# S5 output path: chunk-major y matmuls, on-chip transposes of the gated activations, a shifted state buffer and permuted SSM channels

A Trainium2 kernel in raw Bass, reviewed for correctness before it was run.

## The reference

~~~python
import math
import jax, jax.numpy as jnp
from jax import lax
import numpy as np
D_MODEL = 2048
BATCH = 1
SEQ = 256
DEPTH = 1
CHUNK = 64
RET_WIDTH = D_MODEL // 2
RET_HEADS = 8
RET_HEAD_DIM = RET_WIDTH // RET_HEADS
SSM_WIDTH = D_MODEL - RET_WIDTH
SSM_GROUP = 16
SSM_GROUPS = SSM_WIDTH // SSM_GROUP
SSM_STATE = 64
D_FF = -(-8 * D_MODEL // (3 * 256)) * 256
IN_WIDTH = 4 * RET_WIDTH + SSM_WIDTH
ROPE_BASE = 10000.0
EPS = 1e-6
kernel_name = "hybrid_retention_s5_block"
def rmsnorm(x, g):
    xf = x.astype(jnp.float32)
    y = xf * lax.rsqrt(jnp.mean(xf * xf, axis=-1, keepdims=True) + EPS) * g.astype(jnp.float32)
    return y.astype(x.dtype)
def rope(x, pos):
    dh = x.shape[-1]
    half = dh // 2
    freqs = ROPE_BASE ** (-jnp.arange(half, dtype=jnp.float32) / half)
    ang = pos[:, None] * freqs[None, :]
    cos = jnp.cos(ang)[None, :, None, :]
    sin = jnp.sin(ang)[None, :, None, :]
    xf = x.astype(jnp.float32)
    x1, x2 = xf[..., :half], xf[..., half:]
    return jnp.concatenate([x1 * cos - x2 * sin, x2 * cos + x1 * sin], axis=-1)
def retention_group(q, k, v, g, gn_gain):
    b, s, h, dk = q.shape
    n_chunks = s // CHUNK
    hh = jnp.arange(h, dtype=jnp.float32)
    log_g = jnp.log1p(-(2.0 ** (-5.0 - hh)))
    q = q.reshape(b, n_chunks, CHUNK, h, dk)
    k = k.reshape(b, n_chunks, CHUNK, h, dk) * (dk ** -0.5)
    v = v.astype(jnp.float32).reshape(b, n_chunks, CHUNK, h, dk)
    idx = jnp.arange(CHUNK, dtype=jnp.float32)
    dist = jnp.abs(idx[:, None] - idx[None, :])
    intra_decay = jnp.exp(log_g[:, None, None] * dist)
    scores = jnp.einsum('bnqhd,bnkhd->bnhqk', q, k) * intra_decay
    intra = jnp.einsum('bnhqk,bnkhe->bnqhe', scores, v)
    k_dec = jnp.exp(log_g[None, :] * (CHUNK - 1 - idx)[:, None])
    kv = jnp.einsum('bnchd,bnche->nbhde', k * k_dec[..., None], v)
    chunk_dec = jnp.exp(log_g * CHUNK)[:, None, None]
    def step(state, kv_i):
        return state * chunk_dec + kv_i, state
    _, state_prev = lax.scan(step, jnp.zeros_like(kv[0]), kv)
    q_dec = jnp.exp(log_g[None, :] * (idx + 1.0)[:, None])
    inter = jnp.einsum('bnchd,nbhde->bnche', q * q_dec[..., None], state_prev)
    out = (intra + inter).reshape(b, s, h, dk)
    mu = jnp.mean(out, axis=-1, keepdims=True)
    var = jnp.mean(jnp.square(out - mu), axis=-1, keepdims=True)
    out = ((out - mu) * lax.rsqrt(var + EPS)).reshape(b, s, h * dk) * gn_gain.astype(jnp.float32)
    return jax.nn.silu(g.astype(jnp.float32)) * out
def s5_group(u, a_re, a_im, log_dt, b_re, b_im, c_re, c_im, d_skip, w_glu, b_glu, out_gain):
    b, s, _ = u.shape
    f32 = jnp.float32
    uf = u.astype(f32).reshape(b, s, SSM_GROUPS, SSM_GROUP)
    lam = lax.complex(a_re.astype(f32), a_im.astype(f32))
    dt = jnp.exp(log_dt.astype(f32))[:, None]
    lam_bar = jnp.exp(lam * dt)
    b_c = lax.complex(b_re.astype(f32), b_im.astype(f32))
    b_bar = ((lam_bar - 1.0) / lam)[..., None] * b_c
    bu = lax.complex(jnp.einsum('gpc,bsgc->bsgp', jnp.real(b_bar), uf),
                     jnp.einsum('gpc,bsgc->bsgp', jnp.imag(b_bar), uf))
    a = jnp.broadcast_to(lam_bar, bu.shape)
    def combine(left, right):
        a_l, b_l = left
        a_r, b_r = right
        return a_r * a_l, a_r * b_l + b_r
    _, states = lax.associative_scan(combine, (a, bu), axis=1)
    y = (jnp.einsum('gcp,bsgp->bsgc', c_re.astype(f32), jnp.real(states))
         - jnp.einsum('gcp,bsgp->bsgc', c_im.astype(f32), jnp.imag(states)))
    y = (y + d_skip.astype(f32).reshape(SSM_GROUPS, SSM_GROUP) * uf).reshape(b, s, SSM_WIDTH)
    y1 = jax.nn.gelu(y)
    y = y1 * jax.nn.sigmoid(y1 @ w_glu.astype(f32) + b_glu.astype(f32))
    return rmsnorm(y, out_gain)
def setup_inputs(seed: int = 0) -> dict:
    key = jax.random.key(seed)
    ks = jax.random.split(key, 24)
    f32 = jnp.float32
    L = DEPTH
    def nrm(k, shape, scale):
        return jax.random.normal(k, shape, f32) * scale
    def gain(k, shape):
        return 1.0 + 0.02 * jax.random.normal(k, shape, f32)
    n = jnp.arange(SSM_STATE, dtype=f32)
    return {
        "x": nrm(ks[0], (BATCH, SEQ, D_MODEL), 1.0),
        "norm_mix_g": gain(ks[1], (L, D_MODEL)),
        "w_in": nrm(ks[2], (L, D_MODEL, IN_WIDTH), D_MODEL ** -0.5),
        "ret_gn_g": gain(ks[3], (L, RET_WIDTH)),
        "ssm_a_re": -0.5 + 0.01 * nrm(ks[4], (L, SSM_GROUPS, SSM_STATE), 1.0),
        "ssm_a_im": math.pi * n + 0.01 * nrm(ks[5], (L, SSM_GROUPS, SSM_STATE), 1.0),
        "ssm_log_dt": jax.random.uniform(ks[6], (L, SSM_GROUPS), f32, math.log(1e-3), math.log(1e-1)),
        "ssm_b_re": nrm(ks[7], (L, SSM_GROUPS, SSM_STATE, SSM_GROUP), (2 * SSM_GROUP) ** -0.5),
        "ssm_b_im": nrm(ks[8], (L, SSM_GROUPS, SSM_STATE, SSM_GROUP), (2 * SSM_GROUP) ** -0.5),
        "ssm_c_re": nrm(ks[9], (L, SSM_GROUPS, SSM_GROUP, SSM_STATE), (2 * SSM_STATE) ** -0.5),
        "ssm_c_im": nrm(ks[10], (L, SSM_GROUPS, SSM_GROUP, SSM_STATE), (2 * SSM_STATE) ** -0.5),
        "ssm_d": nrm(ks[11], (L, SSM_WIDTH), 1.0),
        "ssm_w_glu": nrm(ks[12], (L, SSM_WIDTH, SSM_WIDTH), SSM_WIDTH ** -0.5),
        "ssm_b_glu": nrm(ks[13], (L, SSM_WIDTH), 0.01),
        "ssm_out_g": gain(ks[14], (L, SSM_WIDTH)),
        "w_out": nrm(ks[15], (L, D_MODEL, D_MODEL), D_MODEL ** -0.5),
        "norm_ffn_g": gain(ks[16], (L, D_MODEL)),
        "w_gate": nrm(ks[17], (L, D_MODEL, D_FF), D_MODEL ** -0.5),
        "w_up": nrm(ks[18], (L, D_MODEL, D_FF), D_MODEL ** -0.5),
        "w_down": nrm(ks[19], (L, D_FF, D_MODEL), D_FF ** -0.5),
        "norm_final_g": gain(ks[20], (D_MODEL,)),
    }
def reference(x, norm_mix_g, w_in, ret_gn_g, ssm_a_re, ssm_a_im, ssm_log_dt, ssm_b_re, ssm_b_im,
              ssm_c_re, ssm_c_im, ssm_d, ssm_w_glu, ssm_b_glu, ssm_out_g, w_out, norm_ffn_g,
              w_gate, w_up, w_down, norm_final_g):
    b, s, _ = x.shape
    pos = jnp.arange(s, dtype=jnp.float32)
    R = RET_WIDTH
    for l in range(DEPTH):
        h = rmsnorm(x, norm_mix_g[l])
        proj = h @ w_in[l]
        q = rope(proj[..., 0:R].reshape(b, s, RET_HEADS, RET_HEAD_DIM), pos)
        k = rope(proj[..., R:2 * R].reshape(b, s, RET_HEADS, RET_HEAD_DIM), pos)
        v = proj[..., 2 * R:3 * R].reshape(b, s, RET_HEADS, RET_HEAD_DIM)
        g = proj[..., 3 * R:4 * R]
        u = proj[..., 4 * R:]
        y_ret = retention_group(q, k, v, g, ret_gn_g[l])
        y_ssm = s5_group(u, ssm_a_re[l], ssm_a_im[l], ssm_log_dt[l], ssm_b_re[l], ssm_b_im[l],
                         ssm_c_re[l], ssm_c_im[l], ssm_d[l], ssm_w_glu[l], ssm_b_glu[l], ssm_out_g[l])
        mix = jnp.concatenate([y_ret, y_ssm.astype(jnp.float32)], axis=-1).astype(x.dtype)
        x = x + mix @ w_out[l]
        h = rmsnorm(x, norm_ffn_g[l])
        x = x + (jax.nn.silu(h @ w_gate[l]) * (h @ w_up[l])) @ w_down[l]
    return rmsnorm(x, norm_final_g)
_drawn_inputs = setup_inputs
def setup_inputs(seed=0):
    import zlib
    import numpy as np
    out = dict(_drawn_inputs(seed))
    spreads = {}
    factors = {'norm_mix_g': 2.801,
     'ret_gn_g': 54.652,
     'ssm_a_re': 200.0,
     'ssm_b_glu': 45.616,
     'ssm_out_g': 100.96,
     'norm_ffn_g': 18.974,
     'norm_final_g': 23.685,
     'ssm_a_im': 44.008,
     'ssm_log_dt': 45.848,
     'ssm_b_re': 61.48,
     'ssm_b_im': 60.192,
     'ssm_c_re': 60.696,
     'ssm_c_im': 61.384}
    for name, (base, spread) in spreads.items():
        noise = np.random.default_rng([zlib.crc32(name.encode()), seed]).standard_normal(out[name].shape)
        drawn = base * np.exp(spread * noise) if base else spread * noise
        out[name] = __import__('jax').numpy.asarray(drawn.astype(out[name].dtype))
    for name, factor in factors.items():
        out[name] = (out[name] * factor).astype(out[name].dtype)
    return out
~~~

## The kernel before

This version passed the check below.

Parts that the change does not touch are left out, as marked.

~~~python
from contextlib import ExitStack
import numpy as np
import concourse.bass as bass
from concourse import mybir
P = 128
D_MODEL = 2048
SEQ = 256
TOK = SEQ // P
CHUNK = 64
HEADS = 8
HEAD_DIM = 128
RET_W = D_MODEL // 2
GROUPS, STATE, CH = 64, 64, 16
D_FF = -(-8 * D_MODEL // (3 * 256)) * 256
IN_W = 5 * RET_W
KB = D_MODEL // P
NCOL = 512
EPS = 1e-6
LOC, NCH = 8, 32
KPAD = 2 * LOC - 1
RAW = 4
SPL = 4
CK = 2 * NCOL
GRP = KB // 2
IN_COLS = [8, 9, 4, 5, 0, 2, 1, 3, 6, 7]
N_IN = len(IN_COLS) * GRP
N_GLU = 8
N_OUT = 16
# ... lines 29 to 32 left out
FG = D_FF // NCOL
LOOP0 = FFN0 + 2 * GRP
TURN = 3 * GRP
# ... lines 36 to 38 left out
ALU = mybir.AluOpType
ACT = mybir.ActivationFunctionType
V_MIX, V_FFN, V_BGLU, V_OUTG, V_RETG, V_SGN = 0, 16, 32, 40, 48, 56
N_VEC = 58
BG = 8
NB = GROUPS // BG
HALF = GROUPS // 2
HB = NB // 2
YBUF = 3
PARAM_AT = 9
U_TR = (12, 21)
CL_AT = (17, 19, 22, 25, 28, 31, 34, 37)
TAB_AT = (16, 19, 25, 28, 31, 34, 37, 40)
V_AT = tuple(t + 5 for t in TAB_AT)
SCAN_AT = tuple(41 + 4 * k // 5 for k in range(NCH - 2))
QK_AT = tuple(GRP * (gi + 1) + 3 for gi in (4, 5, 6, 7))
QK_TR = (45, 53, 65, 69)
SCORE_AT = (58, 58, 61, 62, 72, 72, 75, 76)
DECAY_AT = (62, 62, 65, 66, 76, 76, 79, 80)
DECAY_LOAD = (55, 55, 65, 66, 70, 71, 80, 81)
HEAD_AT = (61, 62, 65, 66, 75, 76, 78, 79)
STATS_AT = (67, 71, 81, 83)
NORM_AT = (79, 85)
RET_TR = (83, 85)
Y_AT = (64, 65, 67, 68, 70, 71, 73, 74)
Y_STORE, Y_LOAD, Y1T_AT = (75, 81), (77, 82), (80, 84)
GLU_ORDER = ((0, 0), (1, 0), (0, 1), (1, 1), (2, 0), (2, 1), (3, 0), (3, 1))
GLU_END = (3, 4, 6, 8)
SIDE_FIRST = (GLU0 + 3, GLU0 + 4)
SIDE_FIRST_LOW = (CL_AT[0], CL_AT[1], GLU0 + 4)
WARM = 4
def build(nc, A, out):
    ctx = ExitStack()
    def sb(name, shape, dt=F32):
        return ctx.enter_context(nc.sbuf_tensor(name, shape, dt))
    def overlay(*layers):
        made, size = {}, 0
        for layer in layers:
            with ExitStack() as scope:
                for name, shape, dt in layer:
                    made[name] = scope.enter_context(nc.sbuf_tensor(name, shape, dt))
# ... lines 80 to 82 left out
    def sem(name):
        return ctx.enter_context(nc.semaphore(name))
    with ctx:
# ... lines 86 to 105 left out
            [("v", [P, TOK, RET_W], F32), ("sg", [P, TOK, RET_W], F32)],
            [("below_uT", [P, TOK, RET_W], F32), ("uT", [P, 8, SEQ], F32)],
            [("x_tok", [P, TOK, D_MODEL], F32)],
            [("g_final", [P, D_MODEL], F32)],
        )
        v, sg, uT, x_tok, g_final = (m[k] for k in ("v", "sg", "uT", "x_tok", "g_final"))
        m = overlay(
            [("bc", [P, 4, GROUPS, CH], F32), ("bb", [P, GROUPS + 1, CH], F32), ("bbx", [P, GROUPS, CH], F32),
             ("pr", [P, LOC + 1, GROUPS], F32), ("pi", [P, LOC + 1, GROUPS], F32)],
            [("u_loc2", [P, GROUPS, NCH], F32), ("y1", [P, GROUPS, NCH], F32), ("qs", [P, TOK, NCOL], F32),
             ("qr", [P, TOK, NCOL], F32), ("rot", [P, TOK, NCOL], F32)],
            [("zT", [P, 8, SEQ], F32), ("sqT", [P, 8, SEQ], F32), ("y1T", [P, 8, SEQ], F32)],
            [("x_gain", [P, TOK, D_MODEL], F32)],
        )
        bc, bb, bbx, pr, pi = (m[k] for k in ("bc", "bb", "bbx", "pr", "pi"))
        u_loc2, y1, qs, qr, rot, zT, sqT, y1T, x_gain = (
            m[k] for k in ("u_loc2", "y1", "qs", "qr", "rot", "zT", "sqT", "y1T", "x_gain"))
        m = overlay(
            [("cl", [P, 2, BG, LOC + 1, CH], F32), ("cl_t", [P, BG, LOC + 1, CH], F32),
# ... lines 125 to 155 left out
        ss4 = sb("ss4", [P, 2, 4, TOK])
        rstd = sb("rstd", [P, 5, TOK])
        bn = sb("bn", [P, 2 * HEADS, 6])
        mv = sb("mv", [P, 2 * HEADS, 2])
        rv = sb("rv", [P, 2 * HEADS])
        rret = sb("rret", [P, 2 * HEADS])
        ps = ctx.enter_context(nc.psum_tensor("ps", [P, 8, NCOL], F32))
        R_MIX, R_SSM, R_FFN, R_FIN = range(4)
        u_dram = nc.dram_tensor("u_scratch", (RET_W, SEQ), F32, kind="Internal").ap()
        y_dram = nc.dram_tensor("y_scratch", (RET_W, SEQ), F32, kind="Internal").ap()
        k_dram = nc.dram_tensor("k_scratch", (GROUPS, CH, KPAD * CH), F32, kind="Internal").ap()
        c_dram = nc.dram_tensor("c_scratch", (P, GROUPS, P), F32, kind="Internal").ap()
        d_raw = [sem(f"d_raw{i}") for i in range(RAW)]
        d_xT = [sem(f"d_xT{i}") for i in range(KB // 2)]
        d_uTst = [sem(f"d_uTst{i}") for i in range(2)]
        d_u = [sem(f"d_u{i}") for i in range(2)]
        d_xtok = [sem(f"d_xtok{i}") for i in range(TOK)]
        d_bc = [sem(f"d_bc{i}") for i in range(2)]
        d_swap = [sem(f"d_swap{i}") for i in range(2)]
        d_y1st = [sem(f"d_y1st{i}") for i in range(2)]
        d_y1T = [sem(f"d_y1T{i}") for i in range(2)]
        d_dec = [sem(f"d_dec{i}") for i in range(2)]
        d_mt = [sem(f"d_mt{i}") for i in range(YBUF)]
        d_mt_pool = [sem(f"d_mt_pool{i}") for i in range(YBUF)]
        d_clst = [sem(f"d_clst{i}") for i in range(2)]
        d_clr = [sem(f"d_clr{i}") for i in range(YBUF)]
        d_kst = [sem(f"d_kst{i}") for i in range(2)]
        d_vec, d_par, d_rope, d_dsk, d_ident, d_u2, d_xres, d_gfin, d_out = (sem(n) for n in (
            "d_vec", "d_par", "d_rope", "d_dsk", "d_ident", "d_u2", "d_xres", "d_gfin", "d_out"))
        names = (
            "high_done low_done pe_done xh_ready xl_ready proj_free dve_step pool_step scanA_done scanB_done "
            "const_ready warm_ready table_ready c_ready ss_ready rstd_mix_ready rstd_ssm_ready rstd_ffn_ready rstd_fin_ready dt_ready trig_in_ready "
            "trig_ready pow_ready bb_ready uT_mm u_copied cl_ready wb_ready tab_mm wbT_ready "
            "kpsum_free kst_ready signs_ready v_mm v_free mul_ready qr_ready qk_mm qk_free score_mm sT_ready head_mm out_free "
            "bn_ready rret_ready ret_ready retT_mm ret_hi ret_lo y_mm y1_ready y1T_hi_ready y1T_lo_ready sig_ready "
            "zT_ready sqT_ready ssm_hi ssm_lo ssq_mm ssq_ready cols_added last_added h2_mm h2_hi h2_lo x2_sq silu_ready ff_ready "
            "ffT_mm ffT_hi_ready ffT_lo_ready fin_sq gain_done fin_ready fin1_ready"
        ).split()
        S = {n: sem(n) for n in names}
        block = ctx.enter_context(nc.Block())
        def in_col(n):
            return IN_COLS[n // GRP]
        def chunk_source(n):
            if n < GLU0:
# ... lines 200 to 229 left out
        kst_w = kst[:].rearrange("p u h (d c) -> p u h d c", c=CH)
        def state_groups(b, x):
            g = BG * (b % HB)
            return state[:, b // HB, x, :, g:g + BG]
        def load_y_tables(eng, b, rows, signals):
            if b >= YBUF:
                eng.wait_ge(S["y_mm"], b - YBUF + 1)
            for i in rows:
                eng.dma_start(y_tab[i * CH:(i + 1) * CH, b % YBUF, 0],
                              k_dram[s5_group(b), :, i * CH:i * CH + P].rearrange("g c w -> c g w")
                              ).then_inc(signals[b % YBUF], 16)
            if 0 in rows:
                eng.dma_start(y_tab[:, b % YBUF, 1], c_dram[:, s5_group(b)]).then_inc(d_clr[b % YBUF], 16)
        def store_y(eng, h):
            eng.wait_ge(S["y1_ready"], 2 * h + 2)
            for j in range(LOC):
                eng.dma_start(y_dram.rearrange("(g c) (j k) -> j c g k", c=CH, k=NCH)[
                                  j, :, HALF * h:HALF * (h + 1)],
                              y1[j * CH:(j + 1) * CH, HALF * h:HALF * (h + 1)]).then_inc(d_y1st[h], 16)
        def load_y1T(eng, h):
            eng.wait_ge(d_y1st[h], 16 * LOC)
            if h == 0:
                eng.wait_ge(S["qk_mm"], 4)
            rows = slice(HALF * CH * h, HALF * CH * (h + 1))
            eng.dma_start(y1T[:, 4 * h:4 * h + 4], y_dram[rows].rearrange("(b r) p -> r b p", r=P)
                          ).then_inc(d_y1T[h], 16)
        def scan_step(tt, link, done, h, k):
            prev, cur, t = state[:, h, :, k], state[:, h, :, k + 1], scan_t[:, h]
            of_half = mul[:, :, :, HALF * h:HALF * (h + 1)]
            link(tt(t, prev.unsqueeze(1).to_broadcast([P, 2, 2, HALF]), of_half, ALU.mult))
            link(tt(cur, cur, t[:, 0], ALU.add))
            tt(cur[:, 0], cur[:, 0], t[:, 1, 1], ALU.add)
            last = tt(cur[:, 1], cur[:, 1], t[:, 1, 0], ALU.add)
            if k == NCH - 3:
                last.then_inc(done, 1)
            else:
                link(last)
        @block.sync
        def _(sp):
            def load(n, src, turn=None):
# ... lines 270 to 275 left out
                sp.dma_start((raw4 if glu else raw2)[:, slot], src).then_inc(d_raw[slot], 16)
            def u_rows(h, dst, signal):
                for i in range(LOC):
                    sp.dma_start(dst[i * CH:(i + 1) * CH, HALF * h:HALF * (h + 1)],
                                 u_dram.rearrange("(g c) (i k) -> i c g k", c=CH, k=NCH)[
                                     LOC - 1 - i, :, HALF * h:HALF * (h + 1)]).then_inc(signal, 16)
            def load_decay(h):
                if h < 2:
# ... lines 284 to 287 left out
            def before(n):
# ... lines 289 to 295 left out
                if n == 9:
                    sp.dma_start(ident[:], A["ident"]).then_inc(d_ident, 16)
                if n == 14:
                    sp.dma_start(dsk[:], A["dsk"]).then_inc(d_dsk, 16)
# ... lines 300 to 302 left out
                for h in range(2):
                    rows = slice(HALF * CH * h, HALF * CH * (h + 1))
                    if n == U_TR[h] + 9:
                        sp.wait_ge(S["u_copied"], h + 1)
                        sp.dma_start(u_dram[rows].rearrange("(b r) p -> r b p", r=P), uT[:, 4 * h:4 * h + 4]
                                     ).then_inc(d_uTst[h], 16)
                    if n == U_TR[h] + 10:
                        sp.wait_ge(d_uTst[h], 16)
                        u_rows(h, u_loc, d_u[h])
                    if n == V_AT[HB * (h + 1) - 1] + 9:
                        sp.wait_ge(S["v_free"], HB * (h + 1))
                        for x in range(2):
                            sp.dma_start(state[STATE * x:STATE * (x + 1), h, 1],
                                         state[STATE * (1 - x):STATE * (2 - x), h, 0]).then_inc(d_swap[h], 16)
                for h in range(2):
                    if n == Y_STORE[h]:
                        store_y(sp, h)
                    if n == Y_LOAD[h]:
                        load_y1T(sp, h)
                for b in range(NB):
                    if n == CL_AT[b] + 4:
                        sp.wait_ge(S["cl_ready"], b + 1)
                        sp.dma_start(c_dram[:, s5_group(b)],
                                     cl[:, b % 2, :, 1:].rearrange("p g d c -> p g (d c)")
                                     ).then_inc(d_clst[b % 2], 16)
                    if n == TAB_AT[b] + 9:
                        sp.wait_ge(S["kst_ready"], b + 1)
                        for q in range(4):
# ... lines 331 to 349 left out
                if n == GLU0 + 9:
                    sp.wait_ge(S["y_mm"], NB)
                    sp.dma_start(x2[:], A["x_tok"]).then_inc(d_xres, 16)
            for n in range(LOOP0):
                before(n)
                load(n, chunk_source(n))
            sp.wait_ge(S["ret_ready"], 2)
            sp.dma_start(g_final[:], A["g_final"]).then_inc(d_gfin, 16)
            with sp.Fori(0, FG - 1) as j:
# ... lines 359 to 379 left out
        def _(act):
            def high(n, turn=None, at=None):
# ... lines 382 to 386 left out
                else:
                    s = at
                    act.wait_ge(d_raw[s % RAW], turn * (16 * TURN // RAW) + 16 * (s // RAW + 1))
                    act.wait_ge(S["pe_done"], turn * TURN + (s - SPL + 1))
                nc.scalar.activation(w_hi[:, s % SPL], raw[:, s % RAW], ACT.Copy).then_inc(S["high_done"], 1)
            def xh(r):
                act.wait_ge(d_xT[r], 16)
# ... lines 394 to 400 left out
            act.wait_ge(S["warm_ready"], 1)
            nc.scalar.activation(half[:, 0:1], warm[:, 0:1], ACT.Copy).then_inc(S["table_ready"], 1)
            def ret_out(p):
                act.wait_ge(S["head_mm"], 2 * p + 2)
                nc.scalar.activation(ret[:, 2 * p:2 * p + 2].rearrange("p h s -> p (h s)"), ps[:, 7],
                                     ACT.Copy).then_inc(S["out_free"], 1)
            def qk_evac(i):
                act.wait_ge(S["qk_mm"], i + 1)
                dst = (qT, kT)[i % 2][:, 4 * (i // 2):4 * (i // 2) + 4]
                nc.scalar.activation(dst.rearrange("p (a b) s -> p a (b s)", a=2), ps[:, 4:6], ACT.Copy
                                     ).then_inc(S["qk_free"], 1)
            def side(n):
# ... lines 413 to 420 left out
                if n == 16:
                    act.wait_ge(d_bc[1], 16)
                    for x, scale in ((2, vec[:, V_SGN + 1:V_SGN + 2]), (3, -1.0)):
                        flat = bc[:, x].rearrange("p g c -> p (g c)")
                        nc.scalar.activation(flat, flat, ACT.Copy, scale=scale).then_inc(S["c_ready"], 1)
                if n == 8:
                    act.wait_ge(S["trig_in_ready"], 1)
                    nc.scalar.activation(scr[:, 6], scr[:, 4], ACT.Sin).then_inc(S["trig_ready"], 1)
                    nc.scalar.activation(scr[:, 7], scr[:, 4], ACT.Sin, scale=0.5).then_inc(S["trig_ready"], 1)
                if r == 0 and 0 <= gi < len(IN_COLS):
# ... lines 431 to 434 left out
                    for t in range(TOK):
# ... lines 436 to 452 left out
                        if gi == 8 and t == 0:
                            for h in range(2):
                                act.wait_ge(d_uTst[h], 16)
                        nc.scalar.activation(dst, src, func, scale=scale).then_inc(S["proj_free"], 1)
                for h in range(2):
                    if n == U_TR[h] + 4:
                        act.wait_ge(S["uT_mm"], h + 1)
                        nc.scalar.activation(uT[:, 4 * h:4 * h + 4].rearrange("p (a b) s -> p a (b s)", a=2),
                                             ps[:, 4:6], ACT.Copy).then_inc(S["u_copied"], 1)
                for b in range(NB):
                    if n == TAB_AT[b] + 4:
# ... lines 464 to 466 left out
                        nc.scalar.activation(wbT[:, b % 2].rearrange("p (a g) s -> p a (g s)", a=2), ps[:, 4:6],
                                             ACT.Copy).then_inc(S["wbT_ready"], 1)
                        if b == 0:
                            act.wait_ge(S["const_ready"], 1)
                        if b >= 2:
                            act.wait_ge(d_kst[b % 2], 64 * (b // 2))
                        nc.scalar.activation(kst_w[:, b % 2, :, LOC - 1:], ps[:, 6, 0:2 * P]
                                             .rearrange("p (h d c) -> p h d c", h=2, c=CH), ACT.Copy
                                             ).then_inc(S["kpsum_free"], 1)
                    if n == V_AT[b] + 4:
                        act.wait_ge(S["v_mm"], b + 1)
                        nc.scalar.activation(state_groups(b, 0).rearrange("p k g -> p g k"),
                                             ps[:, 7, 0:NCH * BG].rearrange("p (g k) -> p g k", g=BG), ACT.Copy
                                             ).then_inc(S["v_free"], 1)
                for i in range(4):
                    if n == QK_TR[i] + 4:
                        qk_evac(i)
                    if n == HEAD_AT[2 * i + 1] + 4:
                        ret_out(i)
                    if n == Y_AT[2 * i + 1] + 4:
                        act.wait_ge(S["y_mm"], 2 * i + 2)
                        nc.scalar.activation(y1[:, 16 * i:16 * i + 16].rearrange("p g k -> p (g k)"), ps[:, 6],
                                             ACT.Gelu_apprx_tanh).then_inc(S["y1_ready"], 1)
                for h in range(2):
                    if n == Y1T_AT[h]:
                        act.wait_ge(d_y1T[h], 16)
                        act.wait_ge(S["y_mm"], NB)
                        nc.scalar.activation(y1T_parts[h][0][:], y1T[:, 4 * h:4 * h + 4], ACT.Copy
                                             ).then_inc(S["y1T_hi_ready"], 1)
                    if n == RET_TR[h] + 4:
                        ret_high(h)
                for p in range(4):
                    if n == GLU0 + GLU_END[p] + 3:
                        glu_pair(p)
                    if p % 2 and n == GLU0 + GLU_END[p] + 4:
                        glu_half(p // 2)
                c, r = divmod(n - (SSM0 + 9), 4)
                if r == 0 and 0 <= c < 4:
                    h2_high(c)
                    x2_square(c)
            def glu_pair(p):
                act.wait_ge(S["pe_done"], GLU0 + GLU_END[p])
                for j in range(2):
                    c8 = 2 * p + j
                    nc.scalar.activation(zT[:, c8], ps[:, 2 * (p % 2) + j, 0:SEQ], ACT.Sigmoid,
                                         bias=vec[:, V_BGLU + c8:V_BGLU + c8 + 1]).then_inc(S["sig_ready"], 1)
            def glu_half(q):
                act.wait_ge(S["zT_ready"], q + 1)
                nc.scalar.activation(sqT[:, 4 * q:4 * q + 4], zT[:, 4 * q:4 * q + 4], ACT.Square
                                     ).then_inc(S["sqT_ready"], 1)
# ... lines 517 to 520 left out
            def ret_high(q):
                for p in (2 * q, 2 * q + 1):
                    act.wait_ge(S["retT_mm"], p + 1)
                    for h in range(2):
                        nc.scalar.activation(actA_hi[:, 2 * p + h], ps[:, 4 + p, SEQ * h:SEQ * (h + 1)], ACT.Copy,
                                             scale=vec[:, V_RETG + 2 * p + h:V_RETG + 2 * p + h + 1]
                                             ).then_inc(S["ret_hi"], 1)
            def h2_high(c):
                act.wait_ge(S["h2_mm"], c + 1)
# ... lines 530 to 562 left out
            for n in range(FFN0 + GRP + 4, LOOP0 + SPL):
                high(n)
            def turn(j, last=False):
                for c in range(SPL, TURN + SPL):
                    high(None, turn=j, at=LOOP0 + c)
# ... lines 568 to 594 left out
        def _(dve):
            steps = [0]
            def link(ins):
                steps[0] += 1
                ins.then_inc(S["dve_step"], 1)
                dve.wait_ge(S["dve_step"], steps[0])
            tt, ts, stt = nc.vector.tensor_tensor, nc.vector.tensor_scalar, nc.vector.scalar_tensor_tensor
# ... lines 602 to 611 left out
            def xl(r):
# ... lines 613 to 615 left out
                last.then_inc(S["xl_ready"], 1)
            def gain_low(dst, src, at, hi):
                return stt(dst, src, vec[:, at:at + 1], hi.bitcast(F32), ALU.mult, ALU.subtract)
            a_re, a_im = par[:, 0], par[:, 1]
            C1, C2, C3 = 6.28125, 0.0019350051879882812, 3.019916050561733e-07
            MAGIC = 12582912.0
# ... lines 622 to 685 left out
            def s5_inputs():
# ... lines 687 to 691 left out
                link(tt(t_a, bc[:, 1], wide(scr, 13), ALU.mult))
                tt(bb[:, 0:GROUPS], bb[:, 0:GROUPS], t_a, ALU.add).then_inc(S["bb_ready"], 1)
            def d_skip():
                dve.wait_ge(d_dsk, 32)
# ... lines 696 to 820 left out
            def side(n):
# ... lines 822 to 840 left out
                for k in range(NCH - 2):
                    if n == SCAN_AT[k]:
                        if k == 0:
                            dve.wait_ge(d_swap[0], 32)
                        scan_step(tt, link, S["scanA_done"], 0, k)
                for i in range(4):
# ... lines 847 to 863 left out
                if n == RET0 + 10:
                    dve.wait_ge(S["ssq_mm"], 1)
                    ts(ss[:, R_SSM], ps[:, 4, 0:TOK], 1 / RET_W, EPS, ALU.mult, ALU.add).then_inc(S["ssq_ready"], 1)
                c, r = divmod(n - (RET0 + 7), 4)
                if r == 0 and 0 <= c < 4:
# ... lines 869 to 876 left out
            for n in range(LOOP0 + SPL):
# ... lines 878 to 882 left out
                else:
                    low(n)
                    side(n)
            def turn(j, last=False):
                for c in range(SPL, TURN + SPL):
                    low(None, turn=j, at=LOOP0 + c)
# ... lines 889 to 926 left out
        def _(pool):
            steps = [0]
            def link(ins):
                steps[0] += 1
                ins.then_inc(S["pool_step"], 1)
                pool.wait_ge(S["pool_step"], steps[0])
            tt, ts = nc.gpsimd.tensor_tensor, nc.gpsimd.tensor_scalar
            def rsqrt(dst, src, ready, width=TOK):
                tt(dst, src, half[:, 0:width], ALU.pow).then_inc(ready, 1)
            pool.wait_ge(S["table_ready"], 1)
            nc.gpsimd.memset(half[:], -0.5)
            nc.gpsimd.memset(ones[:], 1.0)
            nc.gpsimd.memset(kst_w[:, 0, :, 0:LOC - 1], 0.0)
            nc.gpsimd.memset(kst_w[:, 1, :, 0:LOC - 1], 0.0).then_inc(S["const_ready"], 1)
            link(nc.gpsimd.memset(e_tile[:], float(np.e)))
            pool.wait_ge(d_par, 16)
# ... lines 943 to 961 left out
                    pool.wait_ge(S["wb_ready"], b)
                def b_(x):
                    return x[:, s5_group(b)].unsqueeze(2).to_broadcast([P, BG, LOC, CH])
                def p_(x):
                    return x[:, 0:LOC, s5_group(b)].rearrange("p d g -> p g d").unsqueeze(3).to_broadcast(
                        [P, BG, LOC, CH])
                tt(wb[:], b_(bb), p_(pr), ALU.mult)
                link(tt(wb_t[:], b_(bbx), p_(pi), ALU.mult))
                tt(wb[:], wb[:], wb_t[:], ALU.add).then_inc(S["wb_ready"], 1)
            pool.wait_ge(d_swap[1], 32)
            for k in range(NCH - 2):
                scan_step(tt, link, S["scanB_done"], 1, k)
            for b in range(YBUF, 5):
                load_y_tables(pool, b, range(LOC // 2, LOC), d_mt_pool)
            for q in range(2):
                if q:
                    for b in range(5, NB):
                        load_y_tables(pool, b, range(LOC // 2, LOC), d_mt_pool)
                pool.wait_ge(S["bn_ready"], q + 1)
                at = slice(8 * q, 8 * q + 8)
                link(ts(rv[:, at], mv[:, at, 1], 1.0, EPS, ALU.mult, ALU.add))
# ... lines 983 to 993 left out
        def _(pe):
# ... lines 995 to 999 left out
            def column_chunk(n, s, blocks, banks, first, last):
                for k in range(2):
                    at = slice(NCOL * k, NCOL * (k + 1))
                    hi, lo = blocks[k]
                    for t in range(TOK):
# ... lines 1005 to 1007 left out
                        if 2 * k + t == 3:
                            ins.then_inc(S["pe_done"], 1)
                        if n is not None:
                            beside(n, 2 * k + t)
# ... lines 1012 to 1019 left out
            def u_transposes(h):
# ... lines 1021 to 1026 left out
                for blk in range(4 * h, 4 * h + 4):
                    for t in range(TOK):
                        at = (blk % 2) * SEQ + t * P
                        ins = tr(ps[:, 4 + blk // 2 % 2, at:at + P], u_tok[:, t, P * blk:P * (blk + 1)], ident[:])
                ins.then_inc(S["uT_mm"], 1)
            def tables(b, part):
                if part == 0:
# ... lines 1034 to 1047 left out
                if part == 3:
                    ins.then_inc(S["tab_mm"], 1)
            def chunk_inputs(b, part):
                if part == 0:
# ... lines 1052 to 1054 left out
                    if b:
                        pe.wait_ge(S["v_free"], b)
                for g in (2 * part, 2 * part + 1):
                    ins = mm(ps[:, 7, NCH * g:NCH * (g + 1)], wbT[:, b % 2, g], u_loc[:, BG * b + g],
                             start=True, stop=True)
                if part == 3:
                    ins.then_inc(S["v_mm"], 1)
            def qk_transposes(i):
                pe.wait_ge(S["qr_ready"], i + 1)
# ... lines 1064 to 1069 left out
                for h in range(4):
                    for t in range(TOK):
                        at = (h % 2) * SEQ + t * P
                        ins = tr(ps[:, 4 + h // 2, at:at + P], qr[:, t, P * h:P * (h + 1)], ident[:])
                ins.then_inc(S["qk_mm"], 1)
            def score(h):
                if h % 4 == 0:
# ... lines 1077 to 1079 left out
                for a in range(TOK):
                    ins = mm(ps[:, 4 + h % 2, SEQ * a:SEQ * (a + 1)], kT[:, h, P * a:P * (a + 1)], qT[:, h],
                             start=True, stop=True)
                ins.then_inc(S["score_mm"], 1)
            def head(h):
                pe.wait_ge(S["sT_ready"], h + 1)
                if h == 0:
                    pe.wait_ge(S["proj_free"], 8)
                    pe.wait_ge(S["v_free"], NB)
                elif h % 2 == 0:
                    pe.wait_ge(S["out_free"], h // 2)
                for t in range(TOK):
                    at = (h % 2) * SEQ + t * P
                    for a in range(TOK):
                        ins = mm(ps[:, 7, at:at + P], sT[:, h % 2, a, P * t:P * (t + 1)],
                                 v[:, a, P * h:P * (h + 1)], start=(a == 0), stop=(a == TOK - 1))
                ins.then_inc(S["head_mm"], 1)
            def y_batch(b, part):
                if part == 0:
                    if b == 0:
                        pe.wait_ge(S["scanA_done"], 1)
                        pe.wait_ge(d_u2, 2 * 16 * LOC)
                        pe.wait_ge(S["kpsum_free"], NB)
                    elif b % 2 == 0:
                        pe.wait_ge(S["y1_ready"], b // 2)
                    if b == HB:
                        pe.wait_ge(S["scanB_done"], 1)
                    pe.wait_ge(d_mt[b % YBUF], 16 * LOC + 8 * LOC * (b // YBUF))
                    if b >= YBUF:
                        pe.wait_ge(d_mt_pool[b % YBUF], 8 * LOC * (b // YBUF))
                    pe.wait_ge(d_clr[b % YBUF], 16 * (b // YBUF + 1))
                for g in (2 * part, 2 * part + 1):
                    at = NCH * (BG * (b % 2) + g)
                    mm(ps[:, 6, at:at + NCH], y_tab[:, b % YBUF, 0, g], u_loc2[:, BG * b + g], start=True, stop=False)
                    ins = mm(ps[:, 6, at + 1:at + NCH], y_tab[:, b % YBUF, 1, g],
                             state_groups(b, 0)[:, 0:NCH - 1, g], start=False, stop=True)
                if part == 3:
                    ins.then_inc(S["y_mm"], 1)
            def ret_transposes(q):
                pe.wait_ge(S["ret_ready"], q + 1)
                if q:
                    pe.wait_ge(S["y1_ready"], 4)
                    pe.wait_ge(S["out_free"], 4)
                else:
                    pe.wait_ge(S["sT_ready"], 8)
                for p in (2 * q, 2 * q + 1):
                    for h in range(2):
                        for t in range(TOK):
                            at = SEQ * h + P * t
                            ins = tr(ps[:, 4 + p, at:at + P], ret[:, 2 * p + h, P * t:P * (t + 1)], ident[:])
                    ins.then_inc(S["retT_mm"], 1)
            def channel_squares(part):
                if part == 0:
                    pe.wait_ge(S["const_ready"], 1)
                    pe.wait_ge(S["sqT_ready"], 2)
                    pe.wait_ge(S["ret_lo"], 4)
                t, half_ = divmod(part, 2)
                for k in range(4 * half_, 4 * half_ + 4):
                    ins = mm(ps[:, 4, t:t + 1], sqT[:, k, P * t:P * (t + 1)], ones[:], start=(k == 0), stop=(k == 7))
                if part == 3:
                    ins.then_inc(S["ssq_mm"], 1)
            def h2_transposes(c):
                pe.wait_ge(S["cols_added"], 5 + c)
# ... lines 1143 to 1146 left out
                for k in range(4):
                    for t in range(TOK):
                        at = (k % 2) * SEQ + t * P
                        col = P * (4 * c + k)
                        ins = tr(ps[:, 4 + 2 * (c % 2) + k // 2, at:at + P], x2[:, t, col:col + P], ident[:])
                ins.then_inc(S["h2_mm"], 1)
            def ff_transposes(count, bank=4):
                pe.wait_ge(S["ff_ready"], count)
                for k in range(4):
                    for t in range(TOK):
                        at = (k % 2) * SEQ + t * P
                        ins = tr(ps[:, bank + k // 2, at:at + P], ff_act[:, t, P * k:P * (k + 1)], ident[:])
                ins.then_inc(S["ffT_mm"], 1)
            def beside(n, part):
                for b in range(NB):
# ... lines 1162 to 1169 left out
            def side(n):
                for h in range(2):
                    if n == U_TR[h]:
                        u_transposes(h)
                for i in range(4):
                    if n == QK_TR[i]:
                        qk_transposes(i)
                for h in range(HEADS):
                    if n == HEAD_AT[h]:
                        head(h)
                    if n == SCORE_AT[h]:
                        score(h)
                for q in range(2):
                    if n == RET_TR[q]:
                        ret_transposes(q)
                c, r = divmod(n - (SSM0 + 5), 4)
                if r == 0 and 0 <= c < 4:
                    h2_transposes(c)
            pe.wait_ge(S["warm_ready"], 1)
            for _ in range(WARM):
                mm(ps[:, 7], warm[:, 0:P], warm[:], start=True, stop=True)
            for n in range(N_IN):
# ... lines 1192 to 1199 left out
            for n in range(GLU0, RET0):
                pair, half_ = GLU_ORDER[n - GLU0]
                if half_ == 0:
                    if pair < 2:
                        pe.wait_ge(S["proj_free"], 18 + 2 * pair)
                    else:
                        pe.wait_ge(S["sig_ready"], 2 * (pair - 1))
                pe.wait_ge(S["y1T_lo_ready"], 1 + half_)
                ready(n)
                for k in range(4):
                    hi, lo = (x[:, k] for x in y1T_parts[half_])
                    for j in range(2):
# ... lines 1212 to 1216 left out
                        ins = mm(o, w_lo[:, n % SPL, at], hi, start=False, stop=last)
                ins.then_inc(S["pe_done"], 1)
                side(n)
            for n in range(RET0, FFN0):
# ... lines 1221 to 1224 left out
                if part == 0 and i == 0 and c < 2:
                    pe.wait_ge(S["sig_ready"], 6 + 2 * c)
                if part == 0 and c == 0:
                    pe.wait_ge(S["ret_lo"], 2 * i + 2)
                if part == 1 and c == 0 and i == 0:
                    pe.wait_ge(S["ssm_lo"], 8)
# ... lines 1231 to 1233 left out
            for n in range(FFN0, LOOP0):
# ... lines 1235 to 1243 left out
                side(n)
            def turn(j, final=False):
                for c in range(TURN):
                    part, i = divmod(c, GRP)
# ... lines 1248 to 1270 left out
                col, k = divmod(i, 2)
                if k == 0 and col >= 2:
                    pe.wait_ge(S["last_added"], 2 * (col - 1))
                elif k == 0:
                    pe.wait_ge(S["cols_added"], 4 * (FG - 1) + 7 + col)
                if i == 0:
                    pe.wait_ge(S["ffT_lo_ready"], FG)
                ready(TAIL0 + i)
                column_chunk(None, i % SPL, ff_pair(ffE_hi, ffE_lo, 2 * k), 6 - 2 * (col % 2), k == 0, k == 1)
def _time_order():
    return (LOC * np.arange(NCH)[None, :] + np.arange(LOC)[:, None]).reshape(-1)
def _constants():
    time = _time_order()
    f32 = np.float32
    h = np.arange(HEADS, dtype=np.float64)
    log_g = np.log1p(-(2.0 ** (-5.0 - h)))
    n, m = time[None, :], time[:, None]
    seen = (n // CHUNK >= m // CHUNK)
    dist = np.abs(n - m)
# ... lines 1290 to 1298 left out
        eye16[32 * q:32 * q + CH] = np.eye(CH)
    sign = np.concatenate([-np.ones(STATE), np.ones(STATE)])[:, None]
    return [np.ascontiguousarray(a, dtype=f32) for a in (decay, rope, eye16, np.eye(P), sign)]
def kernel(**inputs):
    import concourse.bacc as bacc
    from concourse.bass_utils import run_bass_kernel_spmd
    a = {k: np.asarray(x) for k, x in inputs.items()}
    decay, rope, eye16, ident, sign = _constants()
    x = a["x"][0].reshape(NCH, LOC, D_MODEL).transpose(1, 0, 2).reshape(SEQ, D_MODEL)
    def cols(name):
        return a[name].reshape(-1, P).T
    def stack(re, im, axes):
        return np.concatenate([a[re][0].transpose(axes), a[im][0].transpose(axes)], 0)
    b, c = (1, 0, 2), (2, 0, 1)
    dsk = np.zeros((4, 2 * CH, GROUPS // 4), np.float32)
    dsk[:, :CH] = a["ssm_d"][0].reshape(GROUPS // 4, 4, CH).transpose(1, 2, 0)
    arrays = {
        "xT": x.T.reshape(KB, P, SEQ).transpose(1, 0, 2),
        "x_tok": x.reshape(TOK, P, D_MODEL).transpose(1, 0, 2),
# ... lines 1318 to 1331 left out
    A = {n: nc.dram_tensor("in_" + n, x.shape, mybir.dt.from_np(x.dtype), kind="ExternalInput").ap()
         for n, x in arrays.items()}
    out = nc.dram_tensor("out", (P, TOK, D_MODEL), F32, kind="ExternalOutput").ap()
# ... lines 1335 to 1339 left out
~~~

## The change

The change removes the DRAM round trip that turned the S5 output into channel-major form. Each y batch now uses the inputs and states as the stationary operand, so four groups fill the four 32-partition quadrants of PSUM bank 6. The GELU result is then transposed on the TensorEngine through banks 7 and 6 and copied into `y1T`. The state buffer moves up one slot with a zero in slot 0, so that one full-width matmul covers every chunk. The SSM channel order that results is absorbed on the host by permuting `ssm_w_glu`, `ssm_b_glu`, `ssm_out_g` and the lower rows of `w_out`.

~~~diff
--- before.py
+++ after.py
@@ -60,9 +60,11 @@
 STATS_AT = (67, 71, 81, 83)
 NORM_AT = (79, 85)
 RET_TR = (83, 85)
 Y_AT = (64, 65, 67, 68, 70, 71, 73, 74)
-Y_STORE, Y_LOAD, Y1T_AT = (75, 81), (77, 82), (80, 84)
+Y1T_MM = (70, 72, 77, 79)
+Y1T_OUT = (74, 76, 81, 83)
+Y1T_AT = (79, 84)
 GLU_ORDER = ((0, 0), (1, 0), (0, 1), (1, 1), (2, 0), (2, 1), (3, 0), (3, 1))
 GLU_END = (3, 4, 6, 8)
 SIDE_FIRST = (GLU0 + 3, GLU0 + 4)
 SIDE_FIRST_LOW = (CL_AT[0], CL_AT[1], GLU0 + 4)
@@ -111,9 +113,9 @@
         v, sg, uT, x_tok, g_final = (m[k] for k in ("v", "sg", "uT", "x_tok", "g_final"))
         m = overlay(
             [("bc", [P, 4, GROUPS, CH], F32), ("bb", [P, GROUPS + 1, CH], F32), ("bbx", [P, GROUPS, CH], F32),
              ("pr", [P, LOC + 1, GROUPS], F32), ("pi", [P, LOC + 1, GROUPS], F32)],
-            [("u_loc2", [P, GROUPS, NCH], F32), ("y1", [P, GROUPS, NCH], F32), ("qs", [P, TOK, NCOL], F32),
+            [("u_loc2", [P, GROUPS, NCH], F32), ("y1", [P, LOC, GROUPS // 4, CH], F32), ("qs", [P, TOK, NCOL], F32),
              ("qr", [P, TOK, NCOL], F32), ("rot", [P, TOK, NCOL], F32)],
             [("zT", [P, 8, SEQ], F32), ("sqT", [P, 8, SEQ], F32), ("y1T", [P, 8, SEQ], F32)],
             [("x_gain", [P, TOK, D_MODEL], F32)],
         )
@@ -161,9 +163,8 @@
         rret = sb("rret", [P, 2 * HEADS])
         ps = ctx.enter_context(nc.psum_tensor("ps", [P, 8, NCOL], F32))
         R_MIX, R_SSM, R_FFN, R_FIN = range(4)
         u_dram = nc.dram_tensor("u_scratch", (RET_W, SEQ), F32, kind="Internal").ap()
-        y_dram = nc.dram_tensor("y_scratch", (RET_W, SEQ), F32, kind="Internal").ap()
         k_dram = nc.dram_tensor("k_scratch", (GROUPS, CH, KPAD * CH), F32, kind="Internal").ap()
         c_dram = nc.dram_tensor("c_scratch", (P, GROUPS, P), F32, kind="Internal").ap()
         d_raw = [sem(f"d_raw{i}") for i in range(RAW)]
         d_xT = [sem(f"d_xT{i}") for i in range(KB // 2)]
@@ -171,10 +172,8 @@
         d_u = [sem(f"d_u{i}") for i in range(2)]
         d_xtok = [sem(f"d_xtok{i}") for i in range(TOK)]
         d_bc = [sem(f"d_bc{i}") for i in range(2)]
         d_swap = [sem(f"d_swap{i}") for i in range(2)]
-        d_y1st = [sem(f"d_y1st{i}") for i in range(2)]
-        d_y1T = [sem(f"d_y1T{i}") for i in range(2)]
         d_dec = [sem(f"d_dec{i}") for i in range(2)]
         d_mt = [sem(f"d_mt{i}") for i in range(YBUF)]
         d_mt_pool = [sem(f"d_mt_pool{i}") for i in range(YBUF)]
         d_clst = [sem(f"d_clst{i}") for i in range(2)]
@@ -186,9 +185,9 @@
             "high_done low_done pe_done xh_ready xl_ready proj_free dve_step pool_step scanA_done scanB_done "
             "const_ready warm_ready table_ready c_ready ss_ready rstd_mix_ready rstd_ssm_ready rstd_ffn_ready rstd_fin_ready dt_ready trig_in_ready "
             "trig_ready pow_ready bb_ready uT_mm u_copied cl_ready wb_ready tab_mm wbT_ready "
             "kpsum_free kst_ready signs_ready v_mm v_free mul_ready qr_ready qk_mm qk_free score_mm sT_ready head_mm out_free "
-            "bn_ready rret_ready ret_ready retT_mm ret_hi ret_lo y_mm y1_ready y1T_hi_ready y1T_lo_ready sig_ready "
+            "bn_ready rret_ready ret_ready retT_mm ret_hi ret_lo y_mm y1_ready zero_ready y1T_mm y1T_ready y1T_hi_ready y1T_lo_ready sig_ready "
             "zT_ready sqT_ready ssm_hi ssm_lo ssq_mm ssq_ready cols_added last_added h2_mm h2_hi h2_lo x2_sq silu_ready ff_ready "
             "ffT_mm ffT_hi_ready ffT_lo_ready fin_sq gain_done fin_ready fin1_ready"
         ).split()
         S = {n: sem(n) for n in names}
@@ -239,23 +238,10 @@
                               k_dram[s5_group(b), :, i * CH:i * CH + P].rearrange("g c w -> c g w")
                               ).then_inc(signals[b % YBUF], 16)
             if 0 in rows:
                 eng.dma_start(y_tab[:, b % YBUF, 1], c_dram[:, s5_group(b)]).then_inc(d_clr[b % YBUF], 16)
-        def store_y(eng, h):
-            eng.wait_ge(S["y1_ready"], 2 * h + 2)
-            for j in range(LOC):
-                eng.dma_start(y_dram.rearrange("(g c) (j k) -> j c g k", c=CH, k=NCH)[
-                                  j, :, HALF * h:HALF * (h + 1)],
-                              y1[j * CH:(j + 1) * CH, HALF * h:HALF * (h + 1)]).then_inc(d_y1st[h], 16)
-        def load_y1T(eng, h):
-            eng.wait_ge(d_y1st[h], 16 * LOC)
-            if h == 0:
-                eng.wait_ge(S["qk_mm"], 4)
-            rows = slice(HALF * CH * h, HALF * CH * (h + 1))
-            eng.dma_start(y1T[:, 4 * h:4 * h + 4], y_dram[rows].rearrange("(b r) p -> r b p", r=P)
-                          ).then_inc(d_y1T[h], 16)
         def scan_step(tt, link, done, h, k):
-            prev, cur, t = state[:, h, :, k], state[:, h, :, k + 1], scan_t[:, h]
+            prev, cur, t = state[:, h, :, k + 1], state[:, h, :, k + 2], scan_t[:, h]
             of_half = mul[:, :, :, HALF * h:HALF * (h + 1)]
             link(tt(t, prev.unsqueeze(1).to_broadcast([P, 2, 2, HALF]), of_half, ALU.mult))
             link(tt(cur, cur, t[:, 0], ALU.add))
             tt(cur[:, 0], cur[:, 0], t[:, 1, 1], ALU.add)
@@ -311,15 +297,10 @@
                         u_rows(h, u_loc, d_u[h])
                     if n == V_AT[HB * (h + 1) - 1] + 9:
                         sp.wait_ge(S["v_free"], HB * (h + 1))
                         for x in range(2):
-                            sp.dma_start(state[STATE * x:STATE * (x + 1), h, 1],
-                                         state[STATE * (1 - x):STATE * (2 - x), h, 0]).then_inc(d_swap[h], 16)
-                for h in range(2):
-                    if n == Y_STORE[h]:
-                        store_y(sp, h)
-                    if n == Y_LOAD[h]:
-                        load_y1T(sp, h)
+                            sp.dma_start(state[STATE * x:STATE * (x + 1), h, 1, 1:],
+                                         state[STATE * (1 - x):STATE * (2 - x), h, 0, 1:]).then_inc(d_swap[h], 16)
                 for b in range(NB):
                     if n == CL_AT[b] + 4:
                         sp.wait_ge(S["cl_ready"], b + 1)
                         sp.dma_start(c_dram[:, s5_group(b)],
@@ -474,23 +455,26 @@
                                              .rearrange("p (h d c) -> p h d c", h=2, c=CH), ACT.Copy
                                              ).then_inc(S["kpsum_free"], 1)
                     if n == V_AT[b] + 4:
                         act.wait_ge(S["v_mm"], b + 1)
-                        nc.scalar.activation(state_groups(b, 0).rearrange("p k g -> p g k"),
-                                             ps[:, 7, 0:NCH * BG].rearrange("p (g k) -> p g k", g=BG), ACT.Copy
-                                             ).then_inc(S["v_free"], 1)
+                        nc.scalar.activation(state_groups(b, 0)[:, 1:].rearrange("p k g -> p g k"),
+                                             ps[:, 7, 0:NCH * BG].rearrange("p (g k) -> p g k", g=BG)[:, :, 0:NCH - 1],
+                                             ACT.Copy).then_inc(S["v_free"], 1)
                 for i in range(4):
                     if n == QK_TR[i] + 4:
                         qk_evac(i)
                     if n == HEAD_AT[2 * i + 1] + 4:
                         ret_out(i)
                     if n == Y_AT[2 * i + 1] + 4:
                         act.wait_ge(S["y_mm"], 2 * i + 2)
-                        nc.scalar.activation(y1[:, 16 * i:16 * i + 16].rearrange("p g k -> p (g k)"), ps[:, 6],
+                        nc.scalar.activation(y1[:, :, 4 * i:4 * i + 4].rearrange("p j a c -> p a j c"),
+                                             ps[:, 6].rearrange("p (a j c) -> p a j c", a=4, j=LOC),
                                              ACT.Gelu_apprx_tanh).then_inc(S["y1_ready"], 1)
+                    if n == Y1T_OUT[i]:
+                        y1T_out(i)
                 for h in range(2):
                     if n == Y1T_AT[h]:
-                        act.wait_ge(d_y1T[h], 16)
+                        act.wait_ge(S["y1T_ready"], 2 * h + 2)
                         act.wait_ge(S["y_mm"], NB)
                         nc.scalar.activation(y1T_parts[h][0][:], y1T[:, 4 * h:4 * h + 4], ACT.Copy
                                              ).then_inc(S["y1T_hi_ready"], 1)
                     if n == RET_TR[h] + 4:
@@ -503,8 +487,17 @@
                 c, r = divmod(n - (SSM0 + 9), 4)
                 if r == 0 and 0 <= c < 4:
                     h2_high(c)
                     x2_square(c)
+            def y1T_out(r):
+                h, part = divmod(r, 2)
+                act.wait_ge(S["y1T_mm"], r + 1)
+                if r == 0:
+                    act.wait_ge(S["qk_mm"], 4)
+                dst = y1T[:, 4 * h:4 * h + 4].rearrange("p q (j k) -> p j q k", j=LOC)
+                nc.scalar.activation(dst[:, 4 * part:4 * part + 4].rearrange("p j q k -> p q j k"),
+                                     ps[:, (7, 6)[h]].rearrange("p (j q k) -> p q j k", j=4, q=4), ACT.Copy
+                                     ).then_inc(S["y1T_ready"], 1)
             def glu_pair(p):
                 act.wait_ge(S["pe_done"], GLU0 + GLU_END[p])
                 for j in range(2):
                     c8 = 2 * p + j
@@ -967,8 +960,10 @@
                         [P, BG, LOC, CH])
                 tt(wb[:], b_(bb), p_(pr), ALU.mult)
                 link(tt(wb_t[:], b_(bbx), p_(pi), ALU.mult))
                 tt(wb[:], wb[:], wb_t[:], ALU.add).then_inc(S["wb_ready"], 1)
+                if b == 1:
+                    nc.gpsimd.memset(state[:, :, 0, 0], 0.0).then_inc(S["zero_ready"], 1)
             pool.wait_ge(d_swap[1], 32)
             for k in range(NCH - 2):
                 scan_step(tt, link, S["scanB_done"], 1, k)
             for b in range(YBUF, 5):
@@ -1087,8 +1082,10 @@
                     pe.wait_ge(S["proj_free"], 8)
                     pe.wait_ge(S["v_free"], NB)
                 elif h % 2 == 0:
                     pe.wait_ge(S["out_free"], h // 2)
+                    if h == 4:
+                        pe.wait_ge(S["y1T_ready"], 2)
                 for t in range(TOK):
                     at = (h % 2) * SEQ + t * P
                     for a in range(TOK):
                         ins = mm(ps[:, 7, at:at + P], sT[:, h % 2, a, P * t:P * (t + 1)],
@@ -1097,8 +1094,9 @@
             def y_batch(b, part):
                 if part == 0:
                     if b == 0:
                         pe.wait_ge(S["scanA_done"], 1)
+                        pe.wait_ge(S["zero_ready"], 1)
                         pe.wait_ge(d_u2, 2 * 16 * LOC)
                         pe.wait_ge(S["kpsum_free"], NB)
                     elif b % 2 == 0:
                         pe.wait_ge(S["y1_ready"], b // 2)
@@ -1107,19 +1105,32 @@
                     pe.wait_ge(d_mt[b % YBUF], 16 * LOC + 8 * LOC * (b // YBUF))
                     if b >= YBUF:
                         pe.wait_ge(d_mt_pool[b % YBUF], 8 * LOC * (b // YBUF))
                     pe.wait_ge(d_clr[b % YBUF], 16 * (b // YBUF + 1))
-                for g in (2 * part, 2 * part + 1):
-                    at = NCH * (BG * (b % 2) + g)
-                    mm(ps[:, 6, at:at + NCH], y_tab[:, b % YBUF, 0, g], u_loc2[:, BG * b + g], start=True, stop=False)
-                    ins = mm(ps[:, 6, at + 1:at + NCH], y_tab[:, b % YBUF, 1, g],
-                             state_groups(b, 0)[:, 0:NCH - 1, g], start=False, stop=True)
-                if part == 3:
+                    for a in range(2):
+                        at = slice(P * (2 * (b % 2) + a), P * (2 * (b % 2) + a + 1))
+                        for q in range(4):
+                            mm(ps[32 * q:32 * q + 32, 6, at], u_loc2[:, BG * b + 4 * a + q],
+                               y_tab[:, b % YBUF, 0, 4 * a + q], start=True, stop=False)
+                        for q in range(4):
+                            ins = mm(ps[32 * q:32 * q + 32, 6, at], state_groups(b, 0)[:, :, 4 * a + q],
+                                     y_tab[:, b % YBUF, 1, 4 * a + q], start=False, stop=True)
                     ins.then_inc(S["y_mm"], 1)
+            def y1_transposes(r):
+                h, part = divmod(r, 2)
+                pe.wait_ge(S["y1_ready"], 2 * h + 2)
+                if r == 0:
+                    pe.wait_ge(S["out_free"], 2)
+                if part:
+                    pe.wait_ge(S["y1T_ready"], r)
+                for i in range(4):
+                    ins = tr(ps[:, (7, 6)[h], P * i:P * (i + 1)],
+                             y1[:, 4 * part + i, 8 * h:8 * h + 8].rearrange("p a c -> p (a c)"), ident[:])
+                ins.then_inc(S["y1T_mm"], 1)
             def ret_transposes(q):
                 pe.wait_ge(S["ret_ready"], q + 1)
                 if q:
-                    pe.wait_ge(S["y1_ready"], 4)
+                    pe.wait_ge(S["y1T_ready"], 4)
                     pe.wait_ge(S["out_free"], 4)
                 else:
                     pe.wait_ge(S["sT_ready"], 8)
                 for p in (2 * q, 2 * q + 1):
@@ -1178,8 +1189,11 @@
                     if n == HEAD_AT[h]:
                         head(h)
                     if n == SCORE_AT[h]:
                         score(h)
+                for r in range(4):
+                    if n == Y1T_MM[r]:
+                        y1_transposes(r)
                 for q in range(2):
                     if n == RET_TR[q]:
                         ret_transposes(q)
                 c, r = divmod(n - (SSM0 + 5), 4)
@@ -1276,8 +1290,9 @@
                 if i == 0:
                     pe.wait_ge(S["ffT_lo_ready"], FG)
                 ready(TAIL0 + i)
                 column_chunk(None, i % SPL, ff_pair(ffE_hi, ffE_lo, 2 * k), 6 - 2 * (col % 2), k == 0, k == 1)
+SSM_ORDER = np.arange(RET_W).reshape(2, 8, 4, CH).transpose(0, 2, 1, 3).reshape(-1)
 def _time_order():
     return (LOC * np.arange(NCH)[None, :] + np.arange(LOC)[:, None]).reshape(-1)
 def _constants():
     time = _time_order()
@@ -1304,8 +1319,11 @@
     from concourse.bass_utils import run_bass_kernel_spmd
     a = {k: np.asarray(x) for k, x in inputs.items()}
     decay, rope, eye16, ident, sign = _constants()
     x = a["x"][0].reshape(NCH, LOC, D_MODEL).transpose(1, 0, 2).reshape(SEQ, D_MODEL)
+    a["ssm_w_glu"] = a["ssm_w_glu"][:, SSM_ORDER][:, :, SSM_ORDER]
+    a["w_out"] = a["w_out"][:, np.concatenate([np.arange(RET_W), RET_W + SSM_ORDER])]
+    a["ssm_b_glu"], a["ssm_out_g"] = a["ssm_b_glu"][:, SSM_ORDER], a["ssm_out_g"][:, SSM_ORDER]
     def cols(name):
         return a[name].reshape(-1, P).T
     def stack(re, im, axes):
         return np.concatenate([a[re][0].transpose(axes), a[im][0].transpose(axes)], 0)
~~~

## The check

The check is the build for the chip, then a run in the instruction-level simulator with its race detector on. The run must end, and the outputs must be finite and agree with the reference within bounds. The ways it can end:

A. it passes
B. a data race: two accesses to the same memory (SBUF, PSUM or DRAM) that nothing orders, a PSUM bank conflict among them
C. a semaphore race: a wait that different increments can meet, or an increment or clear that is not ordered with a wait and can change what the wait sees
D. deadlock or hang: instructions wait on each other for ever, whether the build finds the cycle, the simulator stops, or the run times out
E. NaN or inf turns up in an output or on the way
F. wrong values: finite, but they differ from the reference by more than the check allows
G. a read of memory that was never written or still holds another tile's data, or an access out of bounds
H. the build refuses the kernel: no space, an operand or instruction that the hardware rules do not allow, or a check of the builder such as low-precision accumulation
I. the chip stops the program with an error

## The review, before the run

**PSUM bank 6, accumulation.** Four groups are open at once in one bank, but in different quadrants (`ps[32 * q:32 * q + 32, 6, at]`). The Trainium skill's PSUM page says a start clears written-bits per bank and quadrant, so quadrant 1's start leaves quadrant 0's bits alone. Within a quadrant, the `a=0` pair finishes before the `a=1` start, which clears bits but not data. Batch parity picks columns 0–255 or 256–511, so all 512 columns on 128 partitions are written before the GELU.

**Bank 6, reuse.**
- Even batches wait for `y1_ready >= b // 2`.
- `y1_transposes(2)` waits for `y1_ready >= 4`, and r=3 for `y1T_ready >= 3`.
- `ret_transposes(1)` now waits for `y1T_ready >= 4`.

**Bank 7.** r=0 waits for `out_free >= 2` (heads 0–3 evacuated), and r=1 for `y1T_ready >= 1`. `head(4)` gains `y1T_ready >= 2`.

**Deadlock.** ACT's `high(m)` needs `pe_done >= m-3`, so PE at `side(n)` may wait for ACT up to step n+4.
- PE 70 needs ACT 72; PE 72 needs ACT 74; PE 75 needs ACT 76.
- PE 77 needs ACT 78; PE 79 needs ACT 81; PE 82 needs ACT 84.
- In the other direction, ACT 74, 76, 81 and 83 need PE 70, 72, 77 and 79. All are reachable.
- `head(6)` at PE 78 needs `sT_ready` from DVE 79. If the low half of `y1T` follows `Y1T_AT[0]` to step 79 there, it needs only ACT 79, whose inputs exist by then.

**Counts.** `y_mm` still rises once per batch, now in part 0. `y1T_mm` and `y1T_ready` each reach 4, and `zero_ready` reaches 1. Each has one producing engine.

**Shifted state.** Evacuation writes slots 1..31 from v_0..v_30. The scan reads k+1 and writes k+2 for k=0..29, so it ends at slot 31. The swap copies `1:` only. Slot 0 of the swapped plane stays unwritten, but nothing shown reads it: the scan starts at slot 1 and `y_batch` reads only plane 0. The memset covers both halves, and PE waits for `zero_ready`.

**Overlays.** `y1` keeps its 8 KiB place.
- `y1T` covers `qs` and `qr`. The first `y1T_out` waits for `qk_mm >= 4`, the guard the old DMA used.
- `sqT` covers `y1`. ACT has passed `y1T_mm >= 4` before it writes `sqT`.
- `y1` covers part of `bc`. `y_batch(0)` waits for `scanA_done`, which DVE issues after its last `cl` work.
- `y1T_parts` keeps its `y_mm >= NB` guard.

**ACT writes against PE reads of `y1`.** GELU call 2 (slots 8–11) may overlap transposes of slots 0–7. The bytes are disjoint though interleaved by j, so only a detector that compares bounding ranges would object.

**Layout.** Output columns are (j c), as the old store implied. The transpose gives partition (a c) and column (j q k), and the copy puts q in the block index. A new row is therefore h·512+q·128+a·16+c, and the original channel is h·512+a·64+q·16+c. `SSM_ORDER` with `transpose(0, 2, 1, 3)` is that map. Both axes of `ssm_w_glu`, its bias, the gain and the lower `w_out` rows follow it. RMS over channels does not depend on order. Token order (j k) matches x's host order.

**Operands.** The stationary state slice is [128, 32] with step 32, and access patterns have at most three free dimensions. Column tiles at 32q appear to be in use already for the K tables (`bb` padded by one group, `kst` stored per q). Arithmetic remains fp32.

**Least trust.** The Pool memset of `state[:, :, 0, 0]` comes earlier than the first ACT write, and for half 1 well before step 40. The overlay that holds `state` is not shown. Pool writes the single `wb` for b=1 only after PE has read batch 0's, so the memset follows PE step 16. An early tenant such as a raw x buffer would be finished by then. A tenant alive until the second `u_transposes` at step 21 would race. Nothing shown places one there.

Chances: A 82%, B 8%, C 1%, D 2%, E 1%, F 3%, G 1%, H 2%, I 0%.

Forecast: A.

## The result

The version passed the check. It also gave the right result on a Trainium2 chip.

## Why

The run passed, and the chip gave the right result. No earlier try and no run with a part left out is shown, so each slip named below is not run.

**Bank 6 accumulation.** Each quadrant receives a starting product and then a second product onto it, for `a=0` and then `a=1`. The Trainium skill's PSUM page says that a start clears the written-bits of the whole bank in the quadrants it writes, and leaves the data. The order holds because both `for q in range(4)` loops sit inside `for a in range(2)`: the `a=0` sums are complete before the `a=1` starts clear bits. Issuing all eight starts first would have let the `a=1` starts clear the `a=0` bits. The `a=0` state product would then have replaced its input product.

**Bank 7, lent between heads.**
- `ret_out(1)` runs at ACT step 66+4 = 70.
- The transposes run at PE steps 70 and 72, and ACT copies them out at 74 and 76. `head(4)` comes at PE step 75.
- The first loan is covered by `pe.wait_ge(S["out_free"], 2)`. The second transpose waits by `pe.wait_ge(S["y1T_ready"], r)`.
- `head(4)` is held by `pe.wait_ge(S["y1T_ready"], 2)`. Without that wait, PE step 75 could overwrite the second transpose's result, which ACT copies out at step 76. The older `out_free` wait does not cover that copy.

**Bank 6, reused for transposes.** The last GELU is at ACT step 78. The transpose of step 77 waits for `y1_ready` 4, and the one of step 79 waits for `y1T_ready` 3. `ret_transposes(1)` writes banks 6 and 7, and waits for `y1T_ready` 4 and `out_free` 4.

**Progress.** ACT's weight copies may run ahead of PE up to a limit. From the printed looped form, `s - SPL + 1`, copy m needs `pe_done` of m-3; the straight-line form is left out.
- After PE chunk 72, `pe_done` is 73, so ACT may go on to step 76, and the transpose at PE 72 needs ACT 74.
- PE 75 needs ACT 76, PE 77 needs ACT 78, and PE 79 needs ACT 81. Each is within four steps.
- Moving a copy-out several steps later would have used up that slack.

**Shifted state.** ACT writes chunk inputs 0–30 into slots 1–31. The scan reads slot k+1 and writes k+2 for k = 0 to 29, so it ends at slot 31. Slot k then holds the state entering chunk k, and slot 0 is zero through the Pool memset and `zero_ready`. One memset covers both halves, so one wait in batch 0 serves all eight batches of the in-order PE. The swap copies `1:` only. A swap of the whole plane would have read slot 0 too.

**Buffer `y1T`.** It lies over `qs` and `qr` by size. The guard `act.wait_ge(S["qk_mm"], 4)` moved from the old DMA to ACT's first copy.

**Channel order.** GELU slot A holds groups 4A+q. With A = 8h + a, after the transpose and the copy-out the row is 512h + 128q + 16a + c and the channel is 512h + 64a + 16q + c. `transpose(0, 2, 1, 3)` states that map. It is applied to both axes of `ssm_w_glu`, to the bias and gain, and to the lower rows of `w_out`. Permuting only the input axis of `ssm_w_glu` would have paired gates with the wrong channels, and permuting only its output axis would have paired inputs with the wrong weight rows.

**Not settled by the printed text.** The lines that lay out `state` and pace the Pool batches are left out. The pass shows that the race detector raised nothing over the early memset, but no printed line names what orders it after an earlier tenant of those bytes.

## On a chip

A simulator pass cannot by itself show that silicon keeps four open accumulations apart by quadrant in one bank. The Trainium skill's PSUM page reports groups in different quadrants as independent when measured on trn2, and the chip run of this version gave the right result. Repeated runs and other timings are not shown.

## The review in hindsight

The forecast was right. What decided it was tracing the two lent PSUM banks by step number, "PE 75 needs ACT 76", together with the row-to-channel formula worked out against `SSM_ORDER`. These answered the bank-reuse, progress and channel-order questions mostly from printed lines; the early memset and ACT's straight-line wait rest on lines left out.

One step was weaker than it sounds: "Pool writes the single `wb` for b=1 only after PE has read batch 0's, so the memset follows PE step 16". The printed Pool wait at that place is `pool.wait_ge(S["wb_ready"], b)`, which does not name a PE read. The ordering claimed rests on lines that are left out. The review rightly called that memset the place of least trust, and the pass, not the argument, settled it.

## What to carry to other kernels

When a PSUM bank is lent to a new use between two old ones, check the wait on both sides of the loan, and check that the borrower's reader, not just the old reader, is in the next owner's wait. When groups accumulate in one bank, list starts in issue order per quadrant, because a start clears the bits of the whole bank there. When a layout change is absorbed by permuting weights, derive the row-to-channel formula and apply it to every axis that meets the permuted dimension. When a buffer is shifted by a slot, recheck every writer, scan index and copy range.
